# A change to a kernel

A Trainium2 kernel in Tile for eight cores. Each change is traced through the code before it is run; then its result is given, and at the end why.

## The inputs

From the reference program:

~~~python
D_MODEL = 1024
BATCH = 1
SEQ = 512
DEPTH = 1
CHUNK = 64
N_LEFT_CHUNKS = 8
BAND = (N_LEFT_CHUNKS + 1) * CHUNK
HEAD_DIM = 64
N_HEADS_A = 8
N_HEADS_B = 8
WIDTH_A = N_HEADS_A * HEAD_DIM
WIDTH_B = N_HEADS_B * HEAD_DIM
POOL_WINDOWS = (2, 4, 8, 16)
N_POOL_GROUPS = len(POOL_WINDOWS)
POOL_GROUP_DIM = D_MODEL // 8
WIDTH_C = N_POOL_GROUPS * POOL_GROUP_DIM
N_BRANCHES = 3
MAX_REL_DIST = 2 * CHUNK
REL_TABLE = MAX_REL_DIST + CHUNK
D_FF = 2816
CONV_WIDTH = 3
Q_BLOCK = 128
EPS = 1e-6
IN_SIZES = (WIDTH_A, WIDTH_A, WIDTH_A, WIDTH_B, WIDTH_B, WIDTH_B, WIDTH_C,
            N_BRANCHES * D_MODEL)
IN_COLS = sum(IN_SIZES)
IN_SPLITS = [int(v) for v in np.cumsum(IN_SIZES)[:-1]]
kernel_name = "hybrid_chunk_causal_gated_branches"
_drawn_inputs = setup_float32
def setup_float32(seed: int = 0) -> dict:
    key = jax.random.key(0)
    ks = jax.random.split(key, 20)
    f32 = jnp.float32
    n = lambda k, shape, s: jax.random.normal(k, shape, f32) * s
    L = DEPTH
    return {
        "x": n(ks[0], (BATCH, SEQ, D_MODEL), 1.0),
        "norm_mix": 1.0 + n(ks[1], (L, D_MODEL), 0.05),
        "w_in": n(ks[2], (L, D_MODEL, IN_COLS), D_MODEL ** -0.5),
        "b_gate": n(ks[3], (L, N_BRANCHES * D_MODEL), 0.1),
        "q_norm_a": 1.0 + n(ks[4], (L, HEAD_DIM), 0.05),
        "k_norm_a": 1.0 + n(ks[5], (L, HEAD_DIM), 0.05),
        "rel_bias_a": n(ks[6], (L, N_HEADS_A, REL_TABLE), 0.5),
        "w_pool": n(ks[7], (L, N_POOL_GROUPS, POOL_GROUP_DIM, POOL_GROUP_DIM), POOL_GROUP_DIM ** -0.5),
        "pool_scale": 1.0 + n(ks[8], (L, WIDTH_C), 0.1),
        "w_branch_a": n(ks[9], (L, WIDTH_A, D_MODEL), WIDTH_A ** -0.5),
        "w_branch_b": n(ks[10], (L, WIDTH_B, D_MODEL), WIDTH_B ** -0.5),
        "w_branch_c": n(ks[11], (L, WIDTH_C, D_MODEL), WIDTH_C ** -0.5),
        "w_out": n(ks[12], (L, D_MODEL, D_MODEL), D_MODEL ** -0.5),
        "norm_ffn": 1.0 + n(ks[13], (L, D_MODEL), 0.05),
        "w_up": n(ks[14], (L, D_MODEL, 2 * D_FF), D_MODEL ** -0.5),
        "conv_w": n(ks[15], (L, CONV_WIDTH, 2 * D_FF), CONV_WIDTH ** -0.5),
        "conv_b": n(ks[16], (L, 2 * D_FF), 0.02),
        "w_down": n(ks[17], (L, D_FF, D_MODEL), D_FF ** -0.5),
    }
def setup_float32(seed=0):
    import zlib
    import numpy as np
    out = dict(_drawn_inputs(seed))
    spreads = {}
    factors = {'q_norm_a': 8.0, 'k_norm_a': 8.0, 'conv_b': 4.229}
    for name, (base, spread) in spreads.items():
        noise = np.random.default_rng([zlib.crc32(name.encode()), seed]).standard_normal(out[name].shape)
        drawn = base * np.exp(spread * noise) if base else spread * noise
        out[name] = __import__('jax').numpy.asarray(drawn.astype(out[name].dtype))
    for name, factor in factors.items():
        out[name] = (out[name] * factor).astype(out[name].dtype)
    return out
def setup_inputs():
    return {k: jnp.asarray(v).astype(jnp.bfloat16) for k, v in setup_float32(0).items()}
~~~

## The kernel

This version passes the check below.

~~~python
import ml_dtypes
import numpy as np
import concourse.bass as bass
from concourse import mybir
AF = mybir.ActivationFunctionType
ALU = mybir.AluOpType
AX = mybir.AxisListType
BF = mybir.dt.bfloat16
FH = mybir.dt.float16
F32 = mybir.dt.float32
ALL = ("core_a", "core_b", "hbm")
G = [list(range(8))]
S = 512
D = 1024
EPS = 1e-6
FT = ((0, 128), (128, 128), (256, 96))
def input_shard_spec():
    return {
        "rel_bias_a": (None, ALL, None),
        "b_gate": (None, ALL),
        "pool_scale": (None, ALL),
        "w_down": (None, None, ALL),
    }
def _consts():
    n = np.arange(128)
    eye = (n[:, None] == n[None, :]).astype(np.float32)
    anti = (n[:, None] == 127 - n[None, :]).astype(np.float32)
    tri = np.where(n[:, None] >= n[None, :], -8.0, 0.0)
    strict = np.where(n[:, None] >= n[None, :], -1e30, 0.0)
    chunk = np.where((n[:, None] < 64) & (n[None, :] >= 64), -1e30, 0.0)
    return np.concatenate([eye, anti, tri, strict, chunk], 1).astype(ml_dtypes.bfloat16)
def _bands():
    out = np.zeros((8, 128, 384), np.float32)
    t = np.arange(128)
    for c in range(8):
        win = (2, 4, 8, 16)[c // 2]
        for blk, first in ((0, True), (1, False)):
            cnt = np.minimum(t + 1, win) if first else np.full(128, win)
            inside = (t[:, None] <= t[None, :]) & (t[:, None] > t[None, :] - win)
            out[c, :, blk * 128:(blk + 1) * 128] = inside / cnt[None, :] - np.eye(128)
        out[c, :, 256:384] = ((t[:, None] - 128) > t[None, :] - win) / win
    return out.astype(np.float16)
def kernel(tc, ins, outs):
    nc = tc.nc
    out = outs[0]
    pid = nc.partition_id()
    cst_d = nc.inline_tensor(_consts(), "kc_consts")
    band_d = nc.inline_tensor(_bands(), "kc_bands")
    idh_d = nc.inline_tensor(np.eye(128, dtype=np.float16), "kc_idh")
    ET = mybir.EngineType
    def mm(o, l, r, start=True, stop=True):
        return nc.tensor.matmul(o, l, r, start=start, stop=stop)
    with tc.sbuf_pool(name="sb", bufs=1) as sb, tc.psum_pool(name="ps", bufs=4) as psp, \
            tc.tile_pool(name="dr", bufs=1, space=bass.MemoryType.DRAM) as dr, \
            tc.sbuf_pool(name="wk", bufs=2) as wk, \
            tc.manual_schedule(engines={ET.PE, ET.Activation, ET.DVE, ET.SP, ET.Pool}):
        def pg(shape, dt=F32):
            return psp.tile(shape, dt, name="bank_g", tag="g")
        def pz(shape, dt=F32):
            return psp.tile(shape, dt, name="bank_z", tag="z")
        x = ins["x"]
        w_in = ins["w_in"][0].rearrange("(t p) c -> p t c", p=128)
        nc.scalar.preload_act_table_set("natural_log_exp_and_others")
        xt = sb.tile([128, 4, D], BF, name="xt")
        rows1 = sb.tile([8, 128], BF, name="rows1")
        idh = sb.tile([128, 128], FH, name="idh")
        cst = sb.tile([128, 640], BF, name="cst")
        band = sb.tile([128, 384], FH, name="band")
        wqkv = sb.tile([128, 8, 3, 2, 64], BF, name="wqkv")
        wu = sb.tile([128, 8, 128], BF, name="wu")
        wg = sb.tile([128, 8, 384], BF, name="wg")
        def ldx(i):
            nc.sync.dma_start(out=xt[:, i, :], in_=x[0, 128 * i:128 * (i + 1), :])
        def ldw(xx):
            for br in range(2):
                nc.sync.dma_start(out=wqkv[:, :, xx, br, :],
                                  in_=w_in[:, :, bass.ds(pid * 64 + (br * 1536 + xx * 512), 64)])
        nc.scalar.dma_start(out=rows1[:], in_=ins["norm_mix"][0].rearrange("(t p) -> t p", p=128))
        nc.scalar.dma_start(out=idh[:], in_=idh_d[:, :])
        ldx(0)
        ldx(1)
        ldw(0)
        ldx(2)
        ldw(1)
        ldx(3)
        nc.sync.dma_start(out=cst[:], in_=cst_d[:, :])
        ldw(2)
        nc.sync.dma_start(out=wu[:], in_=w_in[:, :, bass.ds((pid // 2) * 128 + 3072, 128)])
        nc.sync.dma_start(out=wg[:], in_=w_in[:, :, bass.ds(pid * 384 + 3584, 384)])
        fill = sb.tile([128, 640], BF, name="fill")
        nc.vector.memset(fill[:, 0:128], -8.0)
        nc.vector.memset(fill[:, 128:256], 1.0 / 64)
        nc.vector.memset(fill[:, 256:384], 1.0 / 1024)
        nc.vector.memset(fill[:, 384:640], 1.0)
        eps = sb.tile([128, 1], F32, name="eps")
        nc.vector.memset(eps[:], EPS)
        ext = dr.tile([1, 512], BF, name="ext")
        hk = sb.tile([128, 384], BF, name="hk")
        wp = sb.tile([128, 64], BF, name="wp")
        crow = sb.tile([8, 352], BF, name="crow")
        xo = sb.tile([64, D], BF, name="xo")
        rows = sb.tile([16, 128], BF, name="rows")
        nc.vector.memset(rows[:], 0.0)
        erow = sb.tile([1, 512], BF, name="erow")
        nc.gpsimd.dma_start(out=erow[0:1, 64:256], in_=ins["rel_bias_a"][0])
        nc.gpsimd.dma_start(out=rows[0:1, 0:64], in_=ins["q_norm_a"][:, :])
        nc.gpsimd.dma_start(out=rows[1:2, 0:64], in_=ins["k_norm_a"][:, :])
        nc.gpsimd.memset(erow[0:1, 0:64], 0.0)
        nc.gpsimd.tensor_copy(erow[0:1, 256:512], erow[0:1, 255:256].broadcast_to([1, 256]))
        nc.gpsimd.dma_start(out=ext[:], in_=erow[:])
        nc.gpsimd.dma_start(out=rows[2:3, 0:64], in_=ins["pool_scale"][:, :])
        nc.gpsimd.dma_start(out=rows[3:6, :], in_=ins["b_gate"][0].rearrange("(t p) -> t p", p=128))
        e0 = ext[0:1, 0:384]
        nc.gpsimd.dma_start(out=hk[:], in_=bass.AP(tensor=e0.tensor, offset=e0.offset, ap=[[1, 128], [1, 384]]))
        nc.gpsimd.dma_start(out=rows[6:14, :], in_=ins["norm_ffn"][0].rearrange("(t p) -> t p", p=128))
        nc.gpsimd.dma_start(out=band[:], in_=band_d[bass.ds(pid, 1), :, :].rearrange("o p c -> p (o c)"))
        nc.gpsimd.dma_start(out=wp[:], in_=ins["w_pool"][0, bass.ds(pid // 2, 1), :, bass.ds((pid % 2) * 64, 64)]
                            .rearrange("o c e -> c (o e)"))
        nc.gpsimd.dma_start(out=xo[:], in_=x[0, bass.ds(pid * 64, 64), :])
        nc.gpsimd.dma_start(out=crow[0:6, :],
                            in_=ins["conv_w"][0].rearrange("j (h c) -> h j c", h=2)[:, :, bass.ds(pid * 352, 352)])
        nc.gpsimd.dma_start(out=crow[6:8, :],
                            in_=ins["conv_b"][0].rearrange("(h c) -> h c", h=2)[:, bass.ds(pid * 352, 352)])
        I = cst[:, 0:128]
        J = cst[:, 128:256]
        TRI = cst[:, 256:384]
        STRICT = cst[:, 384:512]
        CHUNK = cst[:, 512:640]
        NEG8 = fill[:, 0:128]
        ON64 = fill[:, 128:256]
        ON1K = fill[:, 256:384]
        ONE = fill[:, 384:640]
        def warm(n, cols=512):
            for _ in range(n):
                wps = pz([128, 512])
                mm(wps[:, 0:cols], fill[:, 0:128], fill[:, 0:cols])
        warm(9)
        hT = sb.tile([128, 8, S], FH, name="hT")
        vu = sb.tile([128, 4, 256], BF, name="vu")
        qps = pg([128, S])
        kps = pg([128, S])
        ss = sb.tile([128, 4], F32, name="ss")
        rs = sb.tile([128, 4], F32, name="rs")
        vec1 = sb.tile([128, 8], F32, name="vec1")
        tps = {}
        hs = {}
        def stage_a(i):
            junk = wk.tile([128, D], BF, name="junk", bufs=1)
            nc.scalar.activation(junk[:], xt[:, i, :], AF.Square, scale=1.0 / 32, accum_out=ss[:, i:i + 1])
            nc.scalar.activation(rs[:, i:i + 1], ss[:, i:i + 1], AF.Ln, bias=eps[:])
            nc.scalar.activation(rs[:, i:i + 1], rs[:, i:i + 1], AF.Exp, scale=-0.5)
            hs[i] = wk.tile([128, D], FH, name="h")
            nc.vector.tensor_scalar_mul(hs[i][:], xt[:, i, :], rs[:, i:i + 1])
        def stage_t(i):
            tps[i] = pz([128, 8, 128], FH)
            for k in range(8):
                nc.tensor.transpose(tps[i][:, k, :], hs[i][:, 128 * k:128 * k + 128], idh[:])
        def stage_e(i):
            nc.vector.tensor_tensor(hT[:, :, 128 * i:128 * i + 128], tps[i][:],
                                    vec1[:].unsqueeze(2).broadcast_to([128, 8, 128]), ALU.mult)
        def stage_q(i, xx, dst):
            sl = slice(128 * i, 128 * i + 128)
            for k in range(8):
                mm(dst[:, sl], wqkv[:, k, xx], hT[:, k, sl], k == 0, k == 7)
        def stage_v(i):
            sl = slice(128 * i, 128 * i + 128)
            vps = pg([128, 256])
            for k in range(8):
                mm(vps[:, 0:128], hT[:, k, sl], wqkv[:, k, 2], k == 0, k == 7)
            for k in range(8):
                mm(vps[:, 128:256], hT[:, k, sl], wu[:, k, :], k == 0, k == 7)
            return vps
        def copy_v(i, vps):
            nc.vector.tensor_copy(vu[:, i, :], vps[:])
        vp1 = pz([128, 8])
        mm(vp1[:], rows1[:], idh[0:8, 0:8])
        nc.vector.tensor_copy(vec1[:], vp1[:])
        stage_a(0)
        stage_t(0)
        stage_a(1)
        stage_e(0)
        stage_t(1)
        stage_a(2)
        stage_e(1)
        stage_q(0, 0, qps)
        stage_t(2)
        stage_a(3)
        stage_e(2)
        stage_q(1, 0, qps)
        stage_t(3)
        stage_q(0, 1, kps)
        stage_e(3)
        stage_q(1, 1, kps)
        stage_q(2, 0, qps)
        stage_q(2, 1, kps)
        stage_q(3, 0, qps)
        stage_q(3, 1, kps)
        vp = pz([128, 16], BF)
        nc.tensor.transpose(vp[:], rows[:], I[0:16, 0:16])
        vec = sb.tile([128, 16], F32, name="vec")
        nc.vector.tensor_copy(vec[:], vp[:])
        gffn = vec[:, 6:14]
        nbg = sb.tile([128, 3], F32, name="nbg")
        nc.vector.tensor_scalar_mul(nbg[:], vec[:, 3:6], 0.5)
        psc = sb.tile([64, 1], F32, name="psc")
        nc.vector.tensor_scalar_mul(psc[:], vec[0:64, 2:3], 0.5)
        gq = sb.tile([64, 1], F32, name="gq")
        nc.vector.tensor_scalar_mul(gq[:], vec[0:64, 0:1], 0.125)
        gk = vec[0:64, 1:2]
        wb = []
        for n, nm in enumerate(("w_branch_c", "w_branch_b", "w_branch_a")):
            t = sb.tile([128, 4, D], BF, name=f"wb{n}")
            src = ins[nm][0].rearrange("(t p) d -> p t d", p=128)
            for h in range(2):
                nc.sync.dma_start(out=t[:, 2 * h:2 * h + 2], in_=src[:, 2 * h:2 * h + 2])
            wb.append(t)
        wo = sb.tile([128, 8, D], BF, name="wo")
        for h in range(4):
            nc.sync.dma_start(out=wo[:, 2 * h:2 * h + 2, :],
                              in_=ins["w_out"][0, 256 * h:256 * h + 256, :].rearrange("(t p) d -> p t d", p=128))
        w_up = ins["w_up"][0].rearrange("(t p) c -> p t c", p=128)
        wug = sb.tile([128, 8, 352], BF, name="wug")
        wuv = sb.tile([128, 8, 352], BF, name="wuv")
        for h in range(2):
            hs_ = slice(4 * h, 4 * h + 4)
            nc.sync.dma_start(out=wug[:, hs_], in_=w_up[:, hs_, bass.ds(pid * 352, 352)])
            nc.sync.dma_start(out=wuv[:, hs_], in_=w_up[:, hs_, bass.ds(pid * 352 + 2816, 352)])
        wd = sb.tile([128, 3, 8, 128], BF, name="wd")
        wdv = ins["w_down"][0].rearrange("(r f) c -> f r c", f=352)
        for i, (o, n) in enumerate(FT):
            nc.sync.dma_start(out=wd[0:n, i], in_=wdv[o:o + n])
        qb = sb.tile([128, S], BF, name="qb")
        kb = sb.tile([128, S], BF, name="kb")
        sq = sb.tile([64, 2, S], BF, name="sq")
        rr = sb.tile([128, S], F32, name="rr")
        qa = sb.tile([64, S], FH, name="qa")
        ka = sb.tile([64, S], FH, name="ka")
        zs, zc, sp, ws = {}, {}, {}, {}
        def W(j):
            return S - 128 * j
        def z_mm(j, last):
            mm(zs[j][:, 0:W(j)], kb[64:128, 128 * j:128 * j + 128], qb[64:128, 128 * j:S], True, False)
            mm(zs[j][:, 0:128], I, STRICT, False, last)
        def b_z(j):
            zs[j] = pz([128, S])
            z_mm(j, True)
        def b_min(j):
            zc[j] = wk.tile([128, S], F32, name="zc", tag="f32w", bufs=5)
            nc.vector.tensor_scalar_min(zc[j][:, 0:W(j)], zs[j][:, 0:W(j)], 320.0)
        def b_e(j):
            nc.scalar.activation(zc[j][:, 0:W(j)], zc[j][:, 0:W(j)], AF.Exp, scale=0.125)
        def b_l(j):
            nc.scalar.activation(zc[j][:, 0:W(j)], zc[j][:, 0:W(j)], AF.Ln, bias=1.0)
        def b_sp(j):
            sp[j] = sb.tile([128, S], BF, name=f"sp{j}")
            nc.vector.scalar_tensor_tensor(sp[j][:, 0:W(j)], zs[j][:, 0:W(j)], 0.125, zc[j][:, 0:W(j)],
                                           ALU.mult, ALU.max)
        def b_c(j):
            z_mm(j, False)
            mm(zs[j][:, 0:W(j)], TRI, sp[j][:, 0:W(j)], False, j == 3)
            for jj in range(j + 1, 4):
                mm(zs[j][:, 128 * (jj - j):W(j)], NEG8, sp[jj][:, 0:W(jj)], False, jj == 3)
        def b_w(j):
            ws[j] = sb.tile([128, S], BF, name=f"w{j}")
            nc.scalar.activation(ws[j][:, 0:W(j)], zs[j][:, 0:W(j)], AF.Exp, scale=0.125)
        st, pm, pts = {}, {}, {}
        def a_s(i):
            n = 128 * (i + 1)
            st[i] = pg([128, S])
            s_ = st[i]
            mm(s_[:, 0:n], qa[:, 128 * i:128 * i + 128], ka[:, 0:n], True, False)
            mm(s_[:, 128 * i:n], hk[:, 0:128], J, False, False)
            if i > 0:
                mm(s_[:, 128 * (i - 1):128 * i], hk[:, 128:256], J, False, False)
            if i > 1:
                mm(s_[:, 0:128 * (i - 1)], hk[0:1, 256:384], ONE[0:1, 0:128 * (i - 1)], False, False)
            mm(s_[:, 128 * i + 64:n], I, CHUNK[:, 64:128], False, True)
        nms, sms = {}, {}
        def a_max(i):
            nms[i] = wk.tile([128, 1], F32, name="nm")
            nc.vector.tensor_reduce(nms[i][:], st[i][:, 0:128 * (i + 1)], AX.X, ALU.max, negate=True)
        def a_exp(i):
            n = 128 * (i + 1)
            pm[i] = wk.tile([128, S], BF, name="p")
            sms[i] = wk.tile([128, 1], F32, name="sm")
            nc.scalar.activation(pm[i][:, 0:n], st[i][:, 0:n], AF.Exp, bias=nms[i][:], accum_out=sms[i][:])
        def a_nrm(i):
            n = 128 * (i + 1)
            nc.vector.reciprocal(sms[i][:], sms[i][:])
            nc.vector.tensor_scalar_mul(pm[i][:, 0:n], pm[i][:, 0:n], sms[i][:])
        def a_t(i):
            pt = pg([128, 4, 128], BF)
            for j in range(i + 1):
                nc.tensor.transpose(pt[:, j, :], pm[i][:, 128 * j:128 * j + 128], I)
            pts[i] = wk.tile([128, 4, 128], BF, name="pts")
            nc.vector.tensor_copy(pts[i][:, 0:i + 1], pt[:, 0:i + 1])
        def a_pv(i):
            for j in range(i + 1):
                mm(oap[:, 128 * i:128 * i + 128], vu[:, j, 0:64], pts[i][:, j, :], j == 0, j == i)
        gt = sb.tile([128, 3, S], BF, name="gt")
        gps = {}
        def g_mm(b, k0, k1):
            if k0 == 0:
                gps[b] = pg([128, S])
            for k in range(k0, k1):
                mm(gps[b][:], wg[:, k, 128 * b:128 * b + 128], hT[:, k, :], k == 0, k == 7)
        def g_t(b):
            nc.scalar.activation(gt[:, b, :], gps[b][:], AF.Tanh, scale=0.5, bias=nbg[:, b:b + 1])
        def xchg(dst, src, stream, **kw):
            with tc.collective(replica_groups=G, shared_outs=[dst], sems=1, stream=stream) as cc:
                (recv,) = cc.sems
                inc = cc.remote_dma_broadcast_einops(dst, src, remote_sem=recv, **kw)
                cc.wait_inc(recv, inc, acquire=[dst])
        nc.vector.tensor_copy(qb[64:128, :], qps[64:128, :])
        nc.scalar.copy(kb[64:128, :], kps[64:128, :])
        nc.scalar.activation(sq[:, 0], qps[0:64, :], AF.Square)
        nc.scalar.activation(sq[:, 1], kps[0:64, :], AF.Square)
        v0 = stage_v(0)
        copy_v(0, v0)
        b_z(0)
        b_z(1)
        b_min(0)
        b_e(0)
        sps = pg([128, S])
        mm(sps[0:64, :], ON64[0:64, 0:64], sq[:, 0])
        mm(sps[64:128, :], ON64[0:64, 0:64], sq[:, 1])
        nc.scalar.activation(rr[:], sps[:], AF.Ln, bias=eps[:])
        nc.scalar.activation(rr[:], rr[:], AF.Exp, scale=-0.5)
        b_z(2)
        b_z(3)
        b_min(1)
        b_l(0)
        v1 = stage_v(1)
        b_min(2)
        nc.vector.scalar_tensor_tensor(qa[:], qps[0:64, :], gq[:], rr[0:64, :], ALU.mult, ALU.mult)
        nc.vector.scalar_tensor_tensor(ka[:], kps[0:64, :], gk, rr[64:128, :], ALU.mult, ALU.mult)
        copy_v(1, v1)
        b_e(1)
        b_l(1)
        b_min(3)
        a_s(0)
        a_s(1)
        b_sp(0)
        a_max(0)
        b_e(2)
        b_l(2)
        a_max(1)
        b_sp(1)
        a_exp(0)
        a_exp(1)
        v2 = stage_v(2)
        copy_v(2, v2)
        b_e(3)
        b_l(3)
        a_nrm(0)
        b_sp(2)
        a_s(2)
        a_nrm(1)
        b_sp(3)
        a_max(2)
        a_exp(2)
        v3 = stage_v(3)
        copy_v(3, v3)
        b_c(3)
        b_c(2)
        b_w(3)
        b_w(2)
        a_s(3)
        a_max(3)
        a_exp(3)
        a_nrm(2)
        b_c(1)
        b_c(0)
        b_w(1)
        b_w(0)
        a_nrm(3)
        oap = pg([64, S])
        for i in range(4):
            a_t(i)
            if i:
                a_pv(i - 1)
        ops_ = pz([64, S])
        for j in range(4):
            mm(ops_[:, 128 * j:S], vu[:, j, 64:128], ws[j][:, 0:W(j)], j == 0, j == 3)
        a_pv(3)
        oa = sb.tile([64, S], BF, name="oa")
        ob = sb.tile([64, S], BF, name="ob")
        oc = sb.tile([64, S], BF, name="oc")
        nc.vector.tensor_scalar_mul(ob[:], ops_[:], 0.5)
        nc.vector.tensor_scalar_mul(oa[:], oap[:], 0.5)
        nc.scalar.preload_act_table_set("silu_and_others")
        def o_xchg(n, o):
            orv = sb.tile([64, 8, 64], BF, name=f"orv{n}")
            xchg(orv[:], o[:].rearrange("p (c s) -> p c s", c=8), f"o{n}", rearrange="R p S s -> S p R s")
            return orv
        ovb = o_xchg(1, ob)
        ova = o_xchg(2, oa)
        pp = pg([128, S])
        for i in range(4):
            sl = slice(128 * i, 128 * i + 128)
            mm(pp[:, sl], vu[:, i, 128:256], band[:, 0:128] if i == 0 else band[:, 128:256], True, i == 0)
            if i:
                mm(pp[:, sl], vu[:, i - 1, 128:256], band[:, 256:384], False, True)
        pl = sb.tile([128, S], BF, name="pl")
        nc.vector.tensor_copy(pl[:], pp[:])
        g_mm(0, 0, 8)
        g_t(0)
        mp = pg([64, S])
        mm(mp[:], wp[:], pl[:])
        nc.vector.tensor_scalar_mul(oc[:], mp[:], psc[:])
        ovc = o_xchg(0, oc)
        g_mm(1, 0, 8)
        g_t(1)
        g_mm(2, 0, 8)
        g_t(2)
        gr = sb.tile([128, 8, 3, 64], BF, name="gr")
        xchg(gr[:], gt[:].rearrange("p b (c s) -> p b c s", c=8), "g", rearrange="R p b S s -> S p R b s")
        gv = gr[:].rearrange("p r b s -> p (r b) s")
        parts = {}
        def okt_(n, orv):
            k_ = sb.tile([128, 4, 64], BF, name=f"okt{n}")
            nc.vector.tensor_copy(k_[0:64], orv[:, 0::2, :])
            nc.vector.tensor_copy(k_[64:128], orv[:, 1::2, :])
            return k_
        ys = {}
        for n, orv in ((1, ovb), (2, ova), (0, ovc)):
            k_ = okt_(n, orv)
            y = pg([128, 8, 64])
            for t in range(8):
                for j in range(4):
                    mm(y[:, t, :], wb[n][:, j, 128 * t:128 * t + 128], k_[:, j, :], j == 0, j == 3)
            ys[n] = y
        warm(4)
        for n, b in ((1, 1), (2, 0), (0, 2)):
            m_ = sb.tile([128, 8, 64], BF, name=f"m{n}")
            nc.vector.scalar_tensor_tensor(m_[:], gv[:, 8 * b:8 * b + 8, :], 1.0, ys[n][:], ALU.add, ALU.mult)
            parts[n] = m_
            if n == 2:
                nc.vector.tensor_tensor(parts[1][:], parts[1][:], parts[2][:], ALU.add)
        mt = sb.tile([128, 8, 64], BF, name="mt")
        nc.vector.tensor_tensor(mt[:], parts[1][:], parts[0][:], ALU.add)
        x2 = pg([128, 8, 64])
        for t in range(8):
            mm(x2[:, t, :], xo[:, 128 * t:128 * t + 128], I[0:64, 0:64], True, False)
            for k in range(8):
                mm(x2[:, t, :], wo[:, k, 128 * t:128 * t + 128], mt[:, k, :], False, k == 7)
        sq2 = sb.tile([128, 8, 64], BF, name="sq2")
        nc.scalar.preload_act_table_set("natural_log_exp_and_others")
        nc.scalar.activation(sq2[:], x2[:], AF.Square)
        x2g = sb.tile([128, 8, 64], F32, name="x2g")
        nc.vector.tensor_tensor(x2g[:], x2[:], gffn.unsqueeze(2).broadcast_to([128, 8, 64]), ALU.mult)
        warm(2)
        s2 = pz([128, 64])
        for t in range(8):
            mm(s2[:], ON1K, sq2[:, t, :], t == 0, t == 7)
        r2 = sb.tile([128, 64], F32, name="r2")
        nc.scalar.activation(r2[:], s2[:], AF.Ln, bias=eps[:])
        nc.scalar.activation(r2[:], r2[:], AF.Exp, scale=-0.5)
        h2 = sb.tile([128, 8, 64], FH, name="h2")
        nc.vector.tensor_tensor(h2[:], x2g[:], r2[:].unsqueeze(1).broadcast_to([128, 8, 64]), ALU.mult)
        h2T = sb.tile([128, 8, S], FH, name="h2T")
        xchg(h2T[:].rearrange("p t (c s) -> p t c s", c=8), h2[:], "h", repeat="R p t s -> S p t R s")
        x2b = sb.tile([128, 8, 64], BF, name="x2b")
        nc.scalar.copy(x2b[:], x2[:])
        nc.scalar.preload_act_table_set("silu_and_others")
        x2r = sb.tile([128, 8, 64], BF, name="x2r")
        xchg(x2r[:], x2b[:], "x", rearrange="R p S s -> S p R s")
        cv = sb.tile([128, 3, 8], F32, name="cv")
        for i, (o, n) in enumerate(FT):
            cp = pz([128, 8], BF)
            nc.tensor.transpose(cp[0:n, :], crow[:, o:o + n], I[0:8, 0:8])
            nc.vector.tensor_copy(cv[0:n, i, :], cp[0:n, :])
        warm(9)
        dps = pz([128, 4, 128])
        us, acts, ags = {}, {}, {}
        def up(i, half, wt):
            o, n = FT[i]
            u = pg([128, S])
            for k in range(8):
                mm(u[0:n, :], wt[:, k, o:o + n], h2T[:, k, :], k == 0, k == 7)
            c_ = wk.tile([128, S], F32, name=f"c{half}", tag="f32w", bufs=5)
            b0 = 3 * half
            nc.scalar.activation(c_[0:n, :], u[0:n, :], AF.Identity, scale=cv[0:n, i, b0 + 2:b0 + 3],
                                 bias=cv[0:n, i, 6 + half:7 + half])
            nc.vector.scalar_tensor_tensor(c_[0:n, 1:S], u[0:n, 0:S - 1], cv[0:n, i, b0 + 1:b0 + 2],
                                           c_[0:n, 1:S], ALU.mult, ALU.add)
            nc.vector.scalar_tensor_tensor(c_[0:n, 2:S], u[0:n, 0:S - 2], cv[0:n, i, b0:b0 + 1],
                                           c_[0:n, 2:S], ALU.mult, ALU.add)
            return c_
        def glu(i, cg, cu):
            o, n = FT[i]
            sg = wk.tile([128, S], F32, name="sg", tag="f32w", bufs=5)
            nc.scalar.activation(sg[0:n, :], cg[0:n, :], AF.Silu)
            act = wk.tile([128, S], BF, name="act")
            nc.vector.tensor_tensor(act[0:n, :], sg[0:n, :], cu[0:n, :], ALU.mult)
            ag = sb.tile([128, 8, S], BF, name=f"ag{i}")
            xchg(ag[0:n], act[0:n, :], f"a{i}", repeat="R p s -> S p R s")
            ags[i] = ag
        def down(i):
            o, n = FT[i]
            for sblk in range(4):
                for r in range(8):
                    mm(dps[:, sblk, :], ags[i][0:n, r, 128 * sblk:128 * sblk + 128], wd[0:n, i, r, :], False,
                       i == 2 and r == 7 and sblk == 3)
        cg = up(0, 0, wug)
        cu = up(0, 1, wuv)
        glu(0, cg, cu)
        for sblk in range(4):
            mm(dps[:, sblk, :], x2r[:].rearrange("p r s -> p (r s)")[:, 128 * sblk:128 * sblk + 128], I,
               sblk == 0, False)
        cg = up(1, 0, wug)
        cu = up(1, 1, wuv)
        glu(1, cg, cu)
        cg = up(2, 0, wug)
        cu = up(2, 1, wuv)
        glu(2, cg, cu)
        down(0)
        down(1)
        warm(6)
        down(2)
        fo = sb.tile([128, 4, 128], BF, name="fo")
        nc.vector.tensor_copy(fo[:], dps[:])
        fin = sb.tile([128, 4, 8, 128], BF, name="fin")
        xchg(fin[:], fo[:], "f", repeat="R p b d -> S p b R d")
        nc.sync.dma_start(out=out[0].rearrange("(b p) d -> p b d", p=128), in_=fin[:].rearrange("p b r d -> p b (r d)"))
~~~

## The check

Each version is built for the chip and then run in the instruction-level simulator with its race detector on. The run must end, and the outputs must be finite and agree with the reference within bounds. A version can fail by a data race, a semaphore race, a deadlock, NaN or inf, wrong values, a read of memory that it has not written, or a refusal by the build. The simulator fills memory that was never written with NaN and refuses most reads of bytes that still belong to an earlier tile. Tile gives a tile its slot at its first write; tiles of one tag take their slots in the order in which the code first writes them, while other ready work may be reordered; a deadlock over slots is found when the kernel is built. The race detector takes semaphore waits and drains, with what follows from them, as order. Queue order serves between TensorE's matmuls and transposes, except in the row-tile case below; on another engine it does not order a compute instruction's write after an earlier compute instruction's read, whatever the distance. It also counts as data races, when nothing orders them, two engines on one PSUM bank and 32-partition quadrant, reads included; two matmuls from different row tiles of one tiling mode into one bank and quadrant; and two Pool instructions in which different Q7 cores both read or both write the same 16 partitions, the cores being counted from each operand's start partition. A wait on an engine's compute instruction covers its earlier compute instructions. Most reads of SBUF or PSUM bytes last written under another tensor's name are refused, padding included.

## Change 1, to the kernel above

~~~diff
--- before.py
+++ after.py
@@ -28,7 +28,7 @@
     tri = np.where(n[:, None] >= n[None, :], -8.0, 0.0)
     strict = np.where(n[:, None] >= n[None, :], -1e30, 0.0)
     chunk = np.where((n[:, None] < 64) & (n[None, :] >= 64), -1e30, 0.0)
-    return np.concatenate([eye, anti, tri, strict, chunk], 1).astype(ml_dtypes.bfloat16)
+    return eye.astype(ml_dtypes.bfloat16), np.concatenate([anti, tri, strict, chunk], 1).astype(ml_dtypes.bfloat16)
 def _bands():
     out = np.zeros((8, 128, 384), np.float32)
     t = np.arange(128)
@@ -44,9 +44,10 @@
     nc = tc.nc
     out = outs[0]
     pid = nc.partition_id()
-    cst_d = nc.inline_tensor(_consts(), "kc_consts")
+    eye, csts = _consts()
+    eye_d = nc.inline_tensor(eye, "kc_eye")
+    cst_d = nc.inline_tensor(csts, "kc_consts")
     band_d = nc.inline_tensor(_bands(), "kc_bands")
-    idh_d = nc.inline_tensor(np.eye(128, dtype=np.float16), "kc_idh")
     ET = mybir.EngineType
     def mm(o, l, r, start=True, stop=True):
         return nc.tensor.matmul(o, l, r, start=start, stop=stop)
@@ -63,98 +64,86 @@
         nc.scalar.preload_act_table_set("natural_log_exp_and_others")
         xt = sb.tile([128, 4, D], BF, name="xt")
         rows1 = sb.tile([8, 128], BF, name="rows1")
-        idh = sb.tile([128, 128], FH, name="idh")
-        cst = sb.tile([128, 640], BF, name="cst")
+        idb = sb.tile([128, 128], BF, name="idb")
+        cst = sb.tile([128, 512], BF, name="cst")
         band = sb.tile([128, 384], FH, name="band")
         wqkv = sb.tile([128, 8, 3, 2, 64], BF, name="wqkv")
         wu = sb.tile([128, 8, 128], BF, name="wu")
         wg = sb.tile([128, 8, 384], BF, name="wg")
-        def ldx(i):
-            nc.sync.dma_start(out=xt[:, i, :], in_=x[0, 128 * i:128 * (i + 1), :])
+        erow = sb.tile([1, 512], BF, name="erow")
+        rows = sb.tile([16, 128], BF, name="rows")
+        ext = dr.tile([1, 512], BF, name="ext")
+        hk = sb.tile([128, 384], BF, name="hk")
+        wp = sb.tile([128, 64], BF, name="wp")
+        crow = sb.tile([8, 352], BF, name="crow")
+        xo = sb.tile([64, D], BF, name="xo")
         def ldw(xx):
             for br in range(2):
                 nc.sync.dma_start(out=wqkv[:, :, xx, br, :],
                                   in_=w_in[:, :, bass.ds(pid * 64 + (br * 1536 + xx * 512), 64)])
         nc.scalar.dma_start(out=rows1[:], in_=ins["norm_mix"][0].rearrange("(t p) -> t p", p=128))
-        nc.scalar.dma_start(out=idh[:], in_=idh_d[:, :])
-        ldx(0)
-        ldx(1)
+        nc.scalar.dma_start(out=idb[:], in_=eye_d[:, :])
+        nc.gpsimd.dma_start(out=erow[0:1, 64:256], in_=ins["rel_bias_a"][0])
+        nc.gpsimd.memset(rows[:], 0.0)
+        nc.gpsimd.dma_start(out=rows[0:1, 0:64], in_=ins["q_norm_a"][:, :])
+        nc.gpsimd.dma_start(out=rows[1:2, 0:64], in_=ins["k_norm_a"][:, :])
+        nc.gpsimd.dma_start(out=rows[2:3, 0:64], in_=ins["pool_scale"][:, :])
+        nc.gpsimd.dma_start(out=rows[3:6, :], in_=ins["b_gate"][0].rearrange("(t p) -> t p", p=128))
+        nc.gpsimd.dma_start(out=rows[6:14, :], in_=ins["norm_ffn"][0].rearrange("(t p) -> t p", p=128))
+        nc.gpsimd.memset(erow[0:1, 0:64], 0.0)
+        nc.gpsimd.tensor_copy(erow[0:1, 256:512], erow[0:1, 255:256].broadcast_to([1, 256]))
+        nc.gpsimd.dma_start(out=ext[:], in_=erow[:])
+        for i in range(4):
+            nc.sync.dma_start(out=xt[:, i, :], in_=x[0, 128 * i:128 * (i + 1), :])
         ldw(0)
-        ldx(2)
         ldw(1)
-        ldx(3)
+        ldw(2)
         nc.sync.dma_start(out=cst[:], in_=cst_d[:, :])
-        ldw(2)
         nc.sync.dma_start(out=wu[:], in_=w_in[:, :, bass.ds((pid // 2) * 128 + 3072, 128)])
-        nc.sync.dma_start(out=wg[:], in_=w_in[:, :, bass.ds(pid * 384 + 3584, 384)])
+        e0 = ext[0:1, 0:384]
+        nc.sync.dma_start(out=hk[:], in_=bass.AP(tensor=e0.tensor, offset=e0.offset, ap=[[1, 128], [1, 384]]))
+        for h in range(2):
+            nc.sync.dma_start(out=wg[:, 4 * h:4 * h + 4], in_=w_in[:, 4 * h:4 * h + 4, bass.ds(pid * 384 + 3584, 384)])
+        nc.sync.dma_start(out=band[:], in_=band_d[bass.ds(pid, 1), :, :].rearrange("o p c -> p (o c)"))
+        nc.sync.dma_start(out=wp[:], in_=ins["w_pool"][0, bass.ds(pid // 2, 1), :, bass.ds((pid % 2) * 64, 64)]
+                          .rearrange("o c e -> c (o e)"))
         fill = sb.tile([128, 640], BF, name="fill")
         nc.vector.memset(fill[:, 0:128], -8.0)
-        nc.vector.memset(fill[:, 128:256], 1.0 / 64)
-        nc.vector.memset(fill[:, 256:384], 1.0 / 1024)
         nc.vector.memset(fill[:, 384:640], 1.0)
         eps = sb.tile([128, 1], F32, name="eps")
         nc.vector.memset(eps[:], EPS)
-        ext = dr.tile([1, 512], BF, name="ext")
-        hk = sb.tile([128, 384], BF, name="hk")
-        wp = sb.tile([128, 64], BF, name="wp")
-        crow = sb.tile([8, 352], BF, name="crow")
-        xo = sb.tile([64, D], BF, name="xo")
-        rows = sb.tile([16, 128], BF, name="rows")
-        nc.vector.memset(rows[:], 0.0)
-        erow = sb.tile([1, 512], BF, name="erow")
-        nc.gpsimd.dma_start(out=erow[0:1, 64:256], in_=ins["rel_bias_a"][0])
-        nc.gpsimd.dma_start(out=rows[0:1, 0:64], in_=ins["q_norm_a"][:, :])
-        nc.gpsimd.dma_start(out=rows[1:2, 0:64], in_=ins["k_norm_a"][:, :])
-        nc.gpsimd.memset(erow[0:1, 0:64], 0.0)
-        nc.gpsimd.tensor_copy(erow[0:1, 256:512], erow[0:1, 255:256].broadcast_to([1, 256]))
-        nc.gpsimd.dma_start(out=ext[:], in_=erow[:])
-        nc.gpsimd.dma_start(out=rows[2:3, 0:64], in_=ins["pool_scale"][:, :])
-        nc.gpsimd.dma_start(out=rows[3:6, :], in_=ins["b_gate"][0].rearrange("(t p) -> t p", p=128))
-        e0 = ext[0:1, 0:384]
-        nc.gpsimd.dma_start(out=hk[:], in_=bass.AP(tensor=e0.tensor, offset=e0.offset, ap=[[1, 128], [1, 384]]))
-        nc.gpsimd.dma_start(out=rows[6:14, :], in_=ins["norm_ffn"][0].rearrange("(t p) -> t p", p=128))
-        nc.gpsimd.dma_start(out=band[:], in_=band_d[bass.ds(pid, 1), :, :].rearrange("o p c -> p (o c)"))
-        nc.gpsimd.dma_start(out=wp[:], in_=ins["w_pool"][0, bass.ds(pid // 2, 1), :, bass.ds((pid % 2) * 64, 64)]
-                            .rearrange("o c e -> c (o e)"))
-        nc.gpsimd.dma_start(out=xo[:], in_=x[0, bass.ds(pid * 64, 64), :])
-        nc.gpsimd.dma_start(out=crow[0:6, :],
-                            in_=ins["conv_w"][0].rearrange("j (h c) -> h j c", h=2)[:, :, bass.ds(pid * 352, 352)])
-        nc.gpsimd.dma_start(out=crow[6:8, :],
-                            in_=ins["conv_b"][0].rearrange("(h c) -> h c", h=2)[:, bass.ds(pid * 352, 352)])
-        I = cst[:, 0:128]
-        J = cst[:, 128:256]
-        TRI = cst[:, 256:384]
-        STRICT = cst[:, 384:512]
-        CHUNK = cst[:, 512:640]
+        nc.vector.memset(fill[:, 128:256], 1.0 / 64)
+        nc.vector.memset(fill[:, 256:384], 1.0 / 1024)
+        I = idb[:]
+        J = cst[:, 0:128]
+        TRI = cst[:, 128:256]
+        STRICT = cst[:, 256:384]
+        CHUNK = cst[:, 384:512]
         NEG8 = fill[:, 0:128]
         ON64 = fill[:, 128:256]
         ON1K = fill[:, 256:384]
         ONE = fill[:, 384:640]
         def warm(n, cols=512):
             for _ in range(n):
-                wps = pz([128, 512])
+                wps = pg([128, 512])
                 mm(wps[:, 0:cols], fill[:, 0:128], fill[:, 0:cols])
-        warm(9)
+        warm(6)
         hT = sb.tile([128, 8, S], FH, name="hT")
-        vu = sb.tile([128, 4, 256], BF, name="vu")
         qps = pg([128, S])
         kps = pg([128, S])
         ss = sb.tile([128, 4], F32, name="ss")
         rs = sb.tile([128, 4], F32, name="rs")
+        rhl = sb.tile([128, 2, 4], BF, name="rhl")
+        rbs = sb.tile([128, S], F32, name="rbs")
         vec1 = sb.tile([128, 8], F32, name="vec1")
         tps = {}
-        hs = {}
         def stage_a(i):
             junk = wk.tile([128, D], BF, name="junk", bufs=1)
             nc.scalar.activation(junk[:], xt[:, i, :], AF.Square, scale=1.0 / 32, accum_out=ss[:, i:i + 1])
-            nc.scalar.activation(rs[:, i:i + 1], ss[:, i:i + 1], AF.Ln, bias=eps[:])
-            nc.scalar.activation(rs[:, i:i + 1], rs[:, i:i + 1], AF.Exp, scale=-0.5)
-            hs[i] = wk.tile([128, D], FH, name="h")
-            nc.vector.tensor_scalar_mul(hs[i][:], xt[:, i, :], rs[:, i:i + 1])
         def stage_t(i):
-            tps[i] = pz([128, 8, 128], FH)
+            tps[i] = pz([128, 8, 128], BF)
             for k in range(8):
-                nc.tensor.transpose(tps[i][:, k, :], hs[i][:, 128 * k:128 * k + 128], idh[:])
+                nc.tensor.transpose(tps[i][:, k, :], xt[:, i, 128 * k:128 * k + 128], I)
         def stage_e(i):
             nc.vector.tensor_tensor(hT[:, :, 128 * i:128 * i + 128], tps[i][:],
                                     vec1[:].unsqueeze(2).broadcast_to([128, 8, 128]), ALU.mult)
@@ -162,50 +151,42 @@
             sl = slice(128 * i, 128 * i + 128)
             for k in range(8):
                 mm(dst[:, sl], wqkv[:, k, xx], hT[:, k, sl], k == 0, k == 7)
-        def stage_v(i):
-            sl = slice(128 * i, 128 * i + 128)
-            vps = pg([128, 256])
-            for k in range(8):
-                mm(vps[:, 0:128], hT[:, k, sl], wqkv[:, k, 2], k == 0, k == 7)
-            for k in range(8):
-                mm(vps[:, 128:256], hT[:, k, sl], wu[:, k, :], k == 0, k == 7)
-            return vps
-        def copy_v(i, vps):
-            nc.vector.tensor_copy(vu[:, i, :], vps[:])
-        vp1 = pz([128, 8])
-        mm(vp1[:], rows1[:], idh[0:8, 0:8])
+        vp1 = pg([128, 8])
+        mm(vp1[:], rows1[:], idb[0:8, 0:8])
         nc.vector.tensor_copy(vec1[:], vp1[:])
-        stage_a(0)
-        stage_t(0)
-        stage_a(1)
-        stage_e(0)
-        stage_t(1)
-        stage_a(2)
-        stage_e(1)
-        stage_q(0, 0, qps)
-        stage_t(2)
-        stage_a(3)
-        stage_e(2)
-        stage_q(1, 0, qps)
-        stage_t(3)
-        stage_q(0, 1, kps)
-        stage_e(3)
-        stage_q(1, 1, kps)
-        stage_q(2, 0, qps)
-        stage_q(2, 1, kps)
+        for i in range(4):
+            stage_a(i)
+            stage_t(i)
+            stage_e(i)
+        nc.scalar.activation(rs[:], ss[:], AF.Ln, bias=eps[:])
+        nc.scalar.activation(rs[:], rs[:], AF.Exp, scale=-0.5)
+        nc.gpsimd.tensor_copy(rhl[:, 0], rs[:])
+        nc.gpsimd.tensor_tensor(rhl[:, 1], rs[:], rhl[:, 0], ALU.subtract)
+        for i in range(3):
+            stage_q(i, 0, qps)
+            stage_q(i, 1, kps)
+        rb = pg([128, S])
+        for i in range(4):
+            for u in range(2):
+                mm(rb[:, 128 * i:128 * i + 128], rhl[:, u, i:i + 1].broadcast_to([128, 128]), I, u == 0, u == 1)
+        nc.scalar.copy(rbs[:], rb[:])
         stage_q(3, 0, qps)
         stage_q(3, 1, kps)
+        qsc = sb.tile([128, S], FH, name="qsc")
+        ksc = sb.tile([128, S], FH, name="ksc")
+        nc.vector.tensor_tensor(qsc[:], qps[:], rbs[:], ALU.mult)
+        nc.vector.tensor_tensor(ksc[:], kps[:], rbs[:], ALU.mult)
         vp = pz([128, 16], BF)
         nc.tensor.transpose(vp[:], rows[:], I[0:16, 0:16])
         vec = sb.tile([128, 16], F32, name="vec")
         nc.vector.tensor_copy(vec[:], vp[:])
         gffn = vec[:, 6:14]
         nbg = sb.tile([128, 3], F32, name="nbg")
-        nc.vector.tensor_scalar_mul(nbg[:], vec[:, 3:6], 0.5)
+        nc.gpsimd.tensor_scalar_mul(nbg[:], vec[:, 3:6], 0.5)
         psc = sb.tile([64, 1], F32, name="psc")
-        nc.vector.tensor_scalar_mul(psc[:], vec[0:64, 2:3], 0.5)
+        nc.gpsimd.tensor_scalar_mul(psc[:], vec[0:64, 2:3], 0.5)
         gq = sb.tile([64, 1], F32, name="gq")
-        nc.vector.tensor_scalar_mul(gq[:], vec[0:64, 0:1], 0.125)
+        nc.gpsimd.tensor_scalar_mul(gq[:], vec[0:64, 0:1], 0.125)
         gk = vec[0:64, 1:2]
         wb = []
         for n, nm in enumerate(("w_branch_c", "w_branch_b", "w_branch_a")):
@@ -218,19 +199,11 @@
         for h in range(4):
             nc.sync.dma_start(out=wo[:, 2 * h:2 * h + 2, :],
                               in_=ins["w_out"][0, 256 * h:256 * h + 256, :].rearrange("(t p) d -> p t d", p=128))
-        w_up = ins["w_up"][0].rearrange("(t p) c -> p t c", p=128)
-        wug = sb.tile([128, 8, 352], BF, name="wug")
-        wuv = sb.tile([128, 8, 352], BF, name="wuv")
-        for h in range(2):
-            hs_ = slice(4 * h, 4 * h + 4)
-            nc.sync.dma_start(out=wug[:, hs_], in_=w_up[:, hs_, bass.ds(pid * 352, 352)])
-            nc.sync.dma_start(out=wuv[:, hs_], in_=w_up[:, hs_, bass.ds(pid * 352 + 2816, 352)])
-        wd = sb.tile([128, 3, 8, 128], BF, name="wd")
-        wdv = ins["w_down"][0].rearrange("(r f) c -> f r c", f=352)
-        for i, (o, n) in enumerate(FT):
-            nc.sync.dma_start(out=wd[0:n, i], in_=wdv[o:o + n])
-        qb = sb.tile([128, S], BF, name="qb")
-        kb = sb.tile([128, S], BF, name="kb")
+        nc.sync.dma_start(out=xo[:], in_=x[0, bass.ds(pid * 64, 64), :])
+        nc.sync.dma_start(out=crow[0:6, :],
+                          in_=ins["conv_w"][0].rearrange("j (h c) -> h j c", h=2)[:, :, bass.ds(pid * 352, 352)])
+        nc.sync.dma_start(out=crow[6:8, :],
+                          in_=ins["conv_b"][0].rearrange("(h c) -> h c", h=2)[:, bass.ds(pid * 352, 352)])
         sq = sb.tile([64, 2, S], BF, name="sq")
         rr = sb.tile([128, S], F32, name="rr")
         qa = sb.tile([64, S], FH, name="qa")
@@ -239,7 +212,7 @@
         def W(j):
             return S - 128 * j
         def z_mm(j, last):
-            mm(zs[j][:, 0:W(j)], kb[64:128, 128 * j:128 * j + 128], qb[64:128, 128 * j:S], True, False)
+            mm(zs[j][:, 0:W(j)], ksc[64:128, 128 * j:128 * j + 128], qsc[64:128, 128 * j:S], True, False)
             mm(zs[j][:, 0:128], I, STRICT, False, last)
         def b_z(j):
             zs[j] = pz([128, S])
@@ -277,12 +250,12 @@
             mm(s_[:, 128 * i + 64:n], I, CHUNK[:, 64:128], False, True)
         nms, sms = {}, {}
         def a_max(i):
-            nms[i] = wk.tile([128, 1], F32, name="nm")
+            nms[i] = wk.tile([128, 1], F32, name="nm", bufs=4)
             nc.vector.tensor_reduce(nms[i][:], st[i][:, 0:128 * (i + 1)], AX.X, ALU.max, negate=True)
         def a_exp(i):
             n = 128 * (i + 1)
-            pm[i] = wk.tile([128, S], BF, name="p")
-            sms[i] = wk.tile([128, 1], F32, name="sm")
+            pm[i] = wk.tile([128, S], BF, name="p", bufs=4)
+            sms[i] = wk.tile([128, 1], F32, name="sm", bufs=4)
             nc.scalar.activation(pm[i][:, 0:n], st[i][:, 0:n], AF.Exp, bias=nms[i][:], accum_out=sms[i][:])
         def a_nrm(i):
             n = 128 * (i + 1)
@@ -296,7 +269,7 @@
             nc.vector.tensor_copy(pts[i][:, 0:i + 1], pt[:, 0:i + 1])
         def a_pv(i):
             for j in range(i + 1):
-                mm(oap[:, 128 * i:128 * i + 128], vu[:, j, 0:64], pts[i][:, j, :], j == 0, j == i)
+                mm(oap[:, 128 * i:128 * i + 128], vv[:, j, 0:64], pts[i][:, j, :], j == 0, j == i)
         gt = sb.tile([128, 3, S], BF, name="gt")
         gps = {}
         def g_mm(b, k0, k1):
@@ -304,121 +277,143 @@
                 gps[b] = pg([128, S])
             for k in range(k0, k1):
                 mm(gps[b][:], wg[:, k, 128 * b:128 * b + 128], hT[:, k, :], k == 0, k == 7)
+        gsc = sb.tile([128, 3, S], FH, name="gsc")
+        def g_r(b):
+            nc.vector.tensor_tensor(gsc[:, b, :], gps[b][:], rbs[:], ALU.mult)
         def g_t(b):
-            nc.scalar.activation(gt[:, b, :], gps[b][:], AF.Tanh, scale=0.5, bias=nbg[:, b:b + 1])
+            nc.scalar.activation(gt[:, b, :], gsc[:, b, :], AF.Tanh, scale=0.5, bias=nbg[:, b:b + 1])
         def xchg(dst, src, stream, **kw):
             with tc.collective(replica_groups=G, shared_outs=[dst], sems=1, stream=stream) as cc:
                 (recv,) = cc.sems
                 inc = cc.remote_dma_broadcast_einops(dst, src, remote_sem=recv, **kw)
                 cc.wait_inc(recv, inc, acquire=[dst])
-        nc.vector.tensor_copy(qb[64:128, :], qps[64:128, :])
-        nc.scalar.copy(kb[64:128, :], kps[64:128, :])
-        nc.scalar.activation(sq[:, 0], qps[0:64, :], AF.Square)
-        nc.scalar.activation(sq[:, 1], kps[0:64, :], AF.Square)
-        v0 = stage_v(0)
-        copy_v(0, v0)
+        vv = sb.tile([128, 4, 128], BF, name="vv")
+        uu = sb.tile([128, 4, 128], BF, name="uu")
+        def v_mm(ps, i, w):
+            sl = slice(128 * i, 128 * i + 128)
+            for k in range(8):
+                mm(ps[:, i, :], hT[:, k, sl], w(k), k == 0, k == 7)
+        def v_w(k):
+            return wqkv[:, k, 2]
+        def u_w(k):
+            return wu[:, k, :]
+        vps = pg([128, 4, 128])
+        v_mm(vps, 0, v_w)
+        v_mm(vps, 1, v_w)
+        nc.scalar.activation(sq[:, 0], qsc[0:64, :], AF.Square)
+        nc.scalar.activation(sq[:, 1], ksc[0:64, :], AF.Square)
         b_z(0)
         b_z(1)
         b_min(0)
         b_e(0)
+        b_min(1)
+        v_mm(vps, 2, v_w)
+        v_mm(vps, 3, v_w)
+        b_z(2)
+        b_z(3)
         sps = pg([128, S])
         mm(sps[0:64, :], ON64[0:64, 0:64], sq[:, 0])
         mm(sps[64:128, :], ON64[0:64, 0:64], sq[:, 1])
+        b_l(0)
         nc.scalar.activation(rr[:], sps[:], AF.Ln, bias=eps[:])
         nc.scalar.activation(rr[:], rr[:], AF.Exp, scale=-0.5)
-        b_z(2)
-        b_z(3)
-        b_min(1)
-        b_l(0)
-        v1 = stage_v(1)
-        b_min(2)
-        nc.vector.scalar_tensor_tensor(qa[:], qps[0:64, :], gq[:], rr[0:64, :], ALU.mult, ALU.mult)
-        nc.vector.scalar_tensor_tensor(ka[:], kps[0:64, :], gk, rr[64:128, :], ALU.mult, ALU.mult)
-        copy_v(1, v1)
         b_e(1)
         b_l(1)
+        b_min(2)
         b_min(3)
-        a_s(0)
-        a_s(1)
-        b_sp(0)
-        a_max(0)
+        for i in range(4):
+            nc.vector.tensor_scalar_mul(vv[:, i, :], vps[:, i, :], rs[:, i:i + 1])
+        ups = pg([128, 4, 128])
+        for i in range(4):
+            v_mm(ups, i, u_w)
+        nc.vector.scalar_tensor_tensor(qa[:], qsc[0:64, :], gq[:], rr[0:64, :], ALU.mult, ALU.mult)
+        nc.vector.scalar_tensor_tensor(ka[:], ksc[0:64, :], gk, rr[64:128, :], ALU.mult, ALU.mult)
         b_e(2)
         b_l(2)
-        a_max(1)
-        b_sp(1)
-        a_exp(0)
-        a_exp(1)
-        v2 = stage_v(2)
-        copy_v(2, v2)
         b_e(3)
         b_l(3)
-        a_nrm(0)
+        b_sp(0)
+        b_sp(1)
+        for i in range(4):
+            nc.scalar.activation(uu[:, i, :], ups[:, i, :], AF.Copy, scale=rs[:, i:i + 1])
         b_sp(2)
+        b_sp(3)
+        a_s(3)
         a_s(2)
-        a_nrm(1)
-        b_sp(3)
+        a_max(3)
+        g_mm(0, 0, 4)
+        a_exp(3)
         a_max(2)
         a_exp(2)
-        v3 = stage_v(3)
-        copy_v(3, v3)
         b_c(3)
         b_c(2)
+        a_nrm(3)
+        a_nrm(2)
         b_w(3)
         b_w(2)
-        a_s(3)
-        a_max(3)
-        a_exp(3)
-        a_nrm(2)
+        g_mm(0, 4, 8)
+        g_r(0)
+        a_s(1)
+        a_s(0)
+        a_max(1)
+        a_max(0)
+        a_exp(1)
+        a_exp(0)
         b_c(1)
         b_c(0)
         b_w(1)
         b_w(0)
-        a_nrm(3)
-        oap = pg([64, S])
-        for i in range(4):
-            a_t(i)
-            if i:
-                a_pv(i - 1)
+        nc.scalar.preload_act_table_set("silu_and_others")
+        a_nrm(1)
+        a_nrm(0)
+        oap = psp.tile([64, S], F32, name="oap", tag="z")
+        a_t(3)
+        a_t(2)
+        a_t(1)
+        a_t(0)
+        g_mm(1, 0, 8)
+        g_r(1)
         ops_ = pz([64, S])
         for j in range(4):
-            mm(ops_[:, 128 * j:S], vu[:, j, 64:128], ws[j][:, 0:W(j)], j == 0, j == 3)
-        a_pv(3)
+            mm(ops_[:, 128 * j:S], vv[:, j, 64:128], ws[j][:, 0:W(j)], j == 0, j == 3)
         oa = sb.tile([64, S], BF, name="oa")
         ob = sb.tile([64, S], BF, name="ob")
         oc = sb.tile([64, S], BF, name="oc")
         nc.vector.tensor_scalar_mul(ob[:], ops_[:], 0.5)
-        nc.vector.tensor_scalar_mul(oa[:], oap[:], 0.5)
-        nc.scalar.preload_act_table_set("silu_and_others")
         def o_xchg(n, o):
             orv = sb.tile([64, 8, 64], BF, name=f"orv{n}")
             xchg(orv[:], o[:].rearrange("p (c s) -> p c s", c=8), f"o{n}", rearrange="R p S s -> S p R s")
             return orv
         ovb = o_xchg(1, ob)
+        for i in range(4):
+            a_pv(i)
+        nc.vector.tensor_scalar_mul(oa[:], oap[:], 0.5)
         ova = o_xchg(2, oa)
+        g_t(0)
+        g_t(1)
+        g_mm(2, 0, 8)
+        g_r(2)
+        g_t(2)
+        gr = sb.tile([128, 8, 3, 64], BF, name="gr")
+        xchg(gr[:], gt[:].rearrange("p b (c s) -> p b c s", c=8), "g", rearrange="R p b S s -> S p R b s")
         pp = pg([128, S])
         for i in range(4):
             sl = slice(128 * i, 128 * i + 128)
-            mm(pp[:, sl], vu[:, i, 128:256], band[:, 0:128] if i == 0 else band[:, 128:256], True, i == 0)
+            mm(pp[:, sl], uu[:, i, :], band[:, 0:128] if i == 0 else band[:, 128:256], True, i == 0)
             if i:
-                mm(pp[:, sl], vu[:, i - 1, 128:256], band[:, 256:384], False, True)
+                mm(pp[:, sl], uu[:, i - 1, :], band[:, 256:384], False, True)
         pl = sb.tile([128, S], BF, name="pl")
         nc.vector.tensor_copy(pl[:], pp[:])
-        g_mm(0, 0, 8)
-        g_t(0)
         mp = pg([64, S])
         mm(mp[:], wp[:], pl[:])
         nc.vector.tensor_scalar_mul(oc[:], mp[:], psc[:])
         ovc = o_xchg(0, oc)
-        g_mm(1, 0, 8)
-        g_t(1)
-        g_mm(2, 0, 8)
-        g_t(2)
-        gr = sb.tile([128, 8, 3, 64], BF, name="gr")
-        xchg(gr[:], gt[:].rearrange("p b (c s) -> p b c s", c=8), "g", rearrange="R p b S s -> S p R b s")
         gv = gr[:].rearrange("p r b s -> p (r b) s")
         parts = {}
         def okt_(n, orv):
-            k_ = sb.tile([128, 4, 64], BF, name=f"okt{n}")
+            k_ = sb.tile([128, 8, 352], BF, name="okt", tag="late0") if n == 2 else sb.tile([128, 4, 64], BF, name=f"okt{n}")
+            if n == 2:
+                k_ = k_[:].rearrange("p t c -> p (t c)")[:, 0:256].rearrange("p (t c) -> p t c", t=4)
             nc.vector.tensor_copy(k_[0:64], orv[:, 0::2, :])
             nc.vector.tensor_copy(k_[64:128], orv[:, 1::2, :])
             return k_
@@ -430,6 +425,17 @@
                 for j in range(4):
                     mm(y[:, t, :], wb[n][:, j, 128 * t:128 * t + 128], k_[:, j, :], j == 0, j == 3)
             ys[n] = y
+        w_up = ins["w_up"][0].rearrange("(t p) c -> p t c", p=128)
+        wug = sb.tile([128, 8, 352], BF, name="wug", tag="late0")
+        wuv = sb.tile([128, 8, 352], BF, name="wuv")
+        for h in range(2):
+            hs_ = slice(4 * h, 4 * h + 4)
+            nc.sync.dma_start(out=wug[:, hs_], in_=w_up[:, hs_, bass.ds(pid * 352, 352)])
+            nc.sync.dma_start(out=wuv[:, hs_], in_=w_up[:, hs_, bass.ds(pid * 352 + 2816, 352)])
+        wd = sb.tile([128, 3, 8, 128], BF, name="wd")
+        wdv = ins["w_down"][0].rearrange("(r f) c -> f r c", f=352)
+        for i, (o, n) in enumerate(FT):
+            nc.sync.dma_start(out=wd[0:n, i], in_=wdv[o:o + n])
         warm(4)
         for n, b in ((1, 1), (2, 0), (0, 2)):
             m_ = sb.tile([128, 8, 64], BF, name=f"m{n}")
~~~

### Trace

1. The hunks in order.
 - `_consts` now returns `eye` apart from a 512-column array. The fp16 identity goes, and `idb` (BF) serves as `I`.
 - Loads are re-ordered. `rows` is memset on Pool, `hk`, `band`, `wp`, `xo` and `crow` move to the SP queue, and `wg` comes in two halves.
 - `warm` and `vp1` move from tag `z` to tag `g`.
 - `stage_a` only squares. `xt` is transposed raw, `rs` is formed once, and `rhl`, `rb`, `rbs` carry it. `qsc`, `ksc` replace `qb`, `kb`.
 - `nbg`, `psc`, `gq` move to Pool. The `w_up` and `w_down` loads move later.
 - `nm`, `p`, `sm` get `bufs=4`. `a_pv` reads `vv`. `gsc` and `g_r` are new.
 - `vu` splits into `vv` and `uu`. The attention order becomes 3, 2, 1, 0, all `a_t` come before all `a_pv`, and `oap` takes tag `z`.
 - `okt` for n=2 shares tag `late0` with `wug`.

2. Constants. Does any slice still use old offsets? `J = cst[:, 0:128]`, `TRI` 128:256, `STRICT` 256:384 and `CHUNK` 384:512 match `[anti, tri, strict, chunk]`, and `cst_d` is 512 wide like `cst`. `idb` is written from `eye_d` before `vp1` and the transposes. This closes.

3. `rows` and `erow`. Pool memsets 16 partitions of `rows` before the DMAs into rows 0, 1, 2, 3:6 and 6:14, so rows 14 and 15 are zero when `rows[:]` is transposed. `erow` gets 64:256 by DMA, 0:64 by memset and 256:512 by copy before `ext[:]` is stored. `hk` reads `ext` from another queue. The Trainium skill's DMA page says that only the completion semaphore orders such a read, and `ext` is a tracked tile, so the dependency yields that wait. All these Pool compute operands start at partition 0, so no core overlap arises.

4. The delayed normalisation. Is the scale right? `rhl[:, 0]` is `rs` rounded to bf16, `rhl[:, 1]` the remainder. For block i, stationary `rhl[:, u, i:i+1].broadcast_to([128, 128])` against `I` gives `rs[token]` on every partition, summed over u=0 (start) and u=1 (stop). `rbs` then holds rs by column, which suits `qps`, `kps` and `gps`. `vv` and `uu` have tokens on partitions and use `rs[:, i:i + 1]`. GpSimd touches only SBUF here (`rs`, `rhl`, `vec`). The arithmetic agrees.

5. PSUM tag `g`, four slots. Up to `vps` the live tiles are `qps`, `kps`, `rb`, `vps`: four. `sps` waits for a release by `nc.scalar.copy(rbs[:], rb[:])` or the `qsc`/`ksc` products, all issued before it is needed. Later `ups`, `st[3]`, `st[2]`, `gps[0]` make four. `st[1]` waits for `uu` or `a_exp(3)`, both of which precede any dependence on `st[1]`. `g_r(0)` stands before `a_max(1)` on DVE and needs only `g_mm(0, 4, 8)`, which PE issues before `a_s(1)`. No cycle.

6. PSUM tag `z`. `zs[0..3]` occupy four slots until `b_w`. `oap` is first written in `a_pv(0)`, after `ops_` on PE, although its `tile()` call stands earlier. Both can take slots released by `b_w(3)` and `b_w(2)`. Nothing blocks here.

7. `wk` tiles in the attention. The order is now `a_t(3)`, `a_t(2)`, `a_t(1)`, `a_t(0)`, then `g_mm(1)`, `g_r(1)`, `ops_`, `ob`, the exchange, and only then `for i in range(4): a_pv(i)`. `pm`, `nm` and `sm` have four slots. How many has `pts`? The line `pts[i] = wk.tile([128, 4, 128], BF, name="pts")` lies between two hunks and is unaltered, and the pool is `tc.sbuf_pool(name="wk", bufs=2)`. So `pts` has two slots.

8. By hand, with DVE in manual program order:
 - `a_t(3)`: the copy into `pts[3]` takes slot one.
 - `a_t(2)`: the copy into `pts[2]` takes slot two.
 - `a_t(1)`: the copy into `pts[1]` needs a slot released by the last reader of `pts[3]` or `pts[2]`. Those readers are the matmuls of `a_pv(3)` and `a_pv(2)`.
 - `a_t(0)`: the copy into `pts[0]` stands behind it on DVE.
 
 On PE the readers run `a_pv(0)`, `a_pv(1)`, `a_pv(2)`, `a_pv(3)`. The first, `a_pv(0)`, reads `pts[0]`, which DVE has not written. So `pts[1]` waits for `a_pv(2)` or `a_pv(3)`, these stand on PE after `a_pv(0)`, and that waits for `pts[0]`, which follows `pts[1]`. The cycle is closed.

9. Can re-ordering break it? `tc.manual_schedule(engines={ET.PE, ET.Activation, ET.DVE, ET.SP, ET.Pool})` fixes both queues. Even with other work re-ordered, tiles of one tag are first written in code order, so `pts[1]` still comes before `pts[0]`. In the old code `a_pv(i - 1)` followed `a_t(i)`: `pts[2]` needed only `a_pv(0)`, already issued before `a_t(2)`. That interleaving has gone.

10. Tag `late0`. `okt` n=2 is first written by DVE before `wug` is loaded, and its readers are the `ys[2]` matmuls, issued before the loads. `wug` is written over all 352 columns in both halves before `up`. The SP wait blocks only `wuv` and `wd` behind it, which `okt` does not need.

11. Space is close to the limit. The `sb` tiles add to 188,384 bytes per partition. `wk` adds 2048 + 10,240 + 128 + 128 + 4096 + 2048 + 2048 = 20,736. The total of 209,120 is under about 208 KiB, so allocation fits.

12. Weighing. The constant slices, the scaling, both PSUM tags, `late0` and space close. The two-slot `pts` cycle depends on no timing and holds on every schedule. The forecast is a deadlock over slots, found when the kernel is built, at the first write of `pts[1]`.

Verdict before the run: it deadlocks (chance of passing: 3 in 100).

### Result

The version deadlocked.

~~~text
concourse.bass_interp.DeadlockException: Deadlock detected!
Tile pts_576 (needed by I-577, InstTensorCopy from kernel.py::269) is waiting for a slot of tag 'pts' (without tag= or offset=, a tile's tag is its name) of pool 'wk' (bufs=2); all of that tag's slots are held by pts_565, pts_571.
If the tiles on a line above must be live at the same time, raise bufs= for their tag or give some of them another tag.
Core 0, ins I-581, InstTensorCopy from kernel.py::269 deadlocked waiting for instruction I-577, InstTensorCopy from kernel.py::269 to start in instruction I-581
Core 0, ins I-591, InstTensorTensor from kernel.py::282 deadlocked waiting for instruction I-581, InstTensorCopy from kernel.py::269 to start in instruction I-591
Core 0, ins I-600, InstTensorScalarPtr from kernel.py::382 deadlocked waiting for instruction I-591, InstTensorTensor from kernel.py::282 to start in instruction I-600
Core 0, ins I-605, InstRemoteDMABroadcastHostgenTriggerAnt from kernel.py::288 deadlocked waiting for instruction I-600, InstTensorScalarPtr from kernel.py::382 to complete in instruction I-605
Core 0, ins I-606, InstRemoteWaitInc from kernel.py::289 deadlocked waiting for instruction I-605, InstRemoteDMABroadcastHostgenTriggerAnt from kernel.py::288 to complete in instruction I-606
Core 0, ins I-607, InstMatmult from kernel.py::53 deadlocked waiting for instruction I-581, InstTensorCopy from kernel.py::269 to complete in instruction I-607
Core 0, ins I-608, InstMatmult from kernel.py::53 deadlocked waiting for instruction I-577, InstTensorCopy from kernel.py::269 to complete in instruction I-608
Core 0, ins I-608, InstMatmult from kernel.py::53 deadlocked waiting for instruction I-607, InstMatmult from kernel.py::53 to start in instruction I-608
Core 0, ins I-609, InstMatmult from kernels/tile_own_f4dbd15b9
~~~

## Trying a fix

Step 8 found it. The message has tile pts_576, written by I-577, waiting while pts_565 and pts_571 hold both slots of tag 'pts'; I-608 waits for I-577 and stands behind I-607, which waits for I-581. Four live tiles need four slots, which keeps the new order.

~~~diff
--- before.py
+++ after.py
@@ -266,5 +266,5 @@
             for j in range(i + 1):
                 nc.tensor.transpose(pt[:, j, :], pm[i][:, 128 * j:128 * j + 128], I)
-            pts[i] = wk.tile([128, 4, 128], BF, name="pts")
+            pts[i] = wk.tile([128, 4, 128], BF, name="pts", bufs=4)
             nc.vector.tensor_copy(pts[i][:, 0:i + 1], pt[:, 0:i + 1])
         def a_pv(i):
~~~

With four slots no copy into `pts` waits for an `a_pv` matmul, so DVE reaches `pts[0]` and PE can run `a_pv(0)`. Two more tiles of 1,024 bytes raise step 9's neighbour, the total of step 11, from 209,120 to 211,168 bytes, about 1,600 under the limit of about 212,800. The margin is thin, and a numerical or slot fault further on may have been hidden, but both PSUM tags count out. Chance of passing: 82 in 100.

The patched version passed the check.

The run confirms the cause and shows that the 2,048 added bytes fit; no second fault shows. The total that the patch raises is that of step 11 alone; step 9 counts no bytes and is not its neighbour. The patched version was not run on a chip. The patch cures the fault for the check and adds no order; it gives up only those bytes per partition. Running `a_pv` as 3, 2, 1, 0 would also break the cycle with two slots, by the code alone; that was not run, and no hunk was tested alone.

## Why change 1 failed

The deciding rule is the message's "all of that tag's slots are held", together with the manual engine order in the code: for tiles that are read, a slot comes back only after its tile's last reader, and the reader of at least one tile that holds a slot must not stand on its queue behind work that needs the waiting tile or a tile written behind it. In the passing kernel `a_pv(i - 1)` followed `a_t(i)`, so each slot's reader was issued before the slot was wanted again, and two slots were enough.

On a chip. The build stops while the instructions are being ordered, so no program exists and nothing reaches a chip.

The trace in hindsight. Steps 7 to 9 decided it: two slots, four tiles written as 3, 2, 1, 0, and readers that run as 0, 1, 2, 3. Step 1 is too wide in "The attention order becomes 3, 2, 1, 0": that is the order of `a_t`, while `a_pv` still runs from 0 to 3, as step 8 has it.

Step 5 holds. `vp1` and the `warm` tiles also use tag `g`, but the `warm` tiles have no reader and `vp1` is read only by the copy into `vec1`, so `qps`, `kps`, `rb` and `vps` fill the four slots and `sps` can take one that the first three give back. The byte counts of step 11 are right too. Step 10 is too narrow in "blocks only `wuv` and `wd`": the second half of `wug` and the final store to `out` also stand on SP behind that wait, but `okt` needs neither, so its conclusion stands.

The patched version settles the doubts of steps 2 to 6, 10 and 11 for the simulator: constants, scaling, both PSUM tags, `late0` and space, the last with 2,048 bytes more than step 11 counted.

To carry over. When a change splits an interleaved produce-and-consume loop into all producers and then all consumers, count the tiles of each tag live at once against its `bufs`, including tags whose line the change leaves untouched. Fewer slots than tiles is not a deadlock by itself: for each tile that waits, ask whether the reader that would free a slot can run before that tile, and those queued behind it, are written.
